# A change to a kernel

A Trainium2 kernel in Tile. Each change is traced through the code before it is run; then its result is given, and at the end why.

## The inputs

From the reference program:

~~~python
D_MODEL = 1024
BATCH = 1
SEQ = 1024
DEPTH = 1
DEC_BATCH = 1
DEC_SEQ = 2048
PAST_LEN = 128
GRID_W = 64
NA_HEADS = 8
NA_HEAD_DIM = 64
NA_WIDTH = NA_HEADS * NA_HEAD_DIM
WIN_R = 8
WIN_C = 16
Q_BLOCK_C = 16
K_BLOCK_C = 32
DN_HEADS = 4
DN_HEAD_DIM = 128
DN_WIDTH = DN_HEADS * DN_HEAD_DIM
CONV_K = 5
CHUNK = 64
N_DIR = 2
EPS = 1e-6
PROJ_SIZES = (3 * NA_WIDTH, NA_WIDTH, 3 * DN_WIDTH, DN_WIDTH, N_DIR * DN_HEADS, N_DIR * DN_HEADS, D_MODEL, D_MODEL)
D_IN = 3 * NA_WIDTH + NA_WIDTH + 3 * DN_WIDTH + DN_WIDTH + 2 * N_DIR * DN_HEADS + 2 * D_MODEL
kernel_name = "hybrid_natten_gdn_encoder"
_drawn_inputs = setup_inputs
def setup_inputs(seed: int = 0) -> dict:
    key = jax.random.key(seed)
    ks = jax.random.split(key, 14)
    nrm = jax.random.normal
    x_prompt = nrm(ks[0], (BATCH, SEQ, D_MODEL), jnp.float32)
    x_sample = nrm(ks[1], (DEC_BATCH, DEC_SEQ, D_MODEL), jnp.float32)
    norm_g = 1.0 + 0.02 * nrm(ks[2], (DEPTH, D_MODEL), jnp.float32)
    w_in = nrm(ks[3], (DEPTH, D_MODEL, D_IN), jnp.float32) * D_MODEL ** -0.5
    attn_q_norm_g = 1.0 + 0.02 * nrm(ks[4], (DEPTH, NA_HEAD_DIM), jnp.float32)
    attn_k_norm_g = 1.0 + 0.02 * nrm(ks[5], (DEPTH, NA_HEAD_DIM), jnp.float32)
    attn_rpb = 0.02 * nrm(ks[6], (DEPTH, NA_HEADS, 2 * WIN_R - 1, 2 * WIN_C - 1), jnp.float32)
    dn_conv_w = nrm(ks[7], (DEPTH, CONV_K, 3 * DN_WIDTH), jnp.float32) * CONV_K ** -0.5
    dn_a_log = jnp.log(jax.random.uniform(ks[8], (DEPTH, N_DIR, DN_HEADS), jnp.float32, minval=1.0, maxval=16.0))
    dt = jnp.exp(jax.random.uniform(ks[9], (DEPTH, N_DIR, DN_HEADS), jnp.float32,
                                    minval=math.log(1e-3), maxval=math.log(1e-1)))
    dn_dt_bias = dt + jnp.log(-jnp.expm1(-dt))
    dn_norm_g = 1.0 + 0.02 * nrm(ks[10], (DEPTH, DN_HEAD_DIM), jnp.float32)
    w_branch_a = nrm(ks[11], (DEPTH, NA_WIDTH, D_MODEL), jnp.float32) * NA_WIDTH ** -0.5
    w_branch_b = nrm(ks[12], (DEPTH, DN_WIDTH, D_MODEL), jnp.float32) * DN_WIDTH ** -0.5
    w_out = nrm(ks[13], (DEPTH, D_MODEL, D_MODEL), jnp.float32) * D_MODEL ** -0.5
    return {"x_prompt": x_prompt, "x_sample": x_sample, "norm_g": norm_g, "w_in": w_in,
            "attn_q_norm_g": attn_q_norm_g, "attn_k_norm_g": attn_k_norm_g, "attn_rpb": attn_rpb,
            "dn_conv_w": dn_conv_w, "dn_a_log": dn_a_log, "dn_dt_bias": dn_dt_bias, "dn_norm_g": dn_norm_g,
            "w_branch_a": w_branch_a, "w_branch_b": w_branch_b, "w_out": w_out}
def setup_inputs(seed=0):
    import zlib
    import numpy as np
    out = dict(_drawn_inputs(seed))
    spreads = {}
    factors = {'norm_g': 5.43,
     'attn_q_norm_g': 8.0,
     'attn_k_norm_g': 8.0,
     'attn_rpb': 112.337,
     'dn_norm_g': 23.926}
    for name, (base, spread) in spreads.items():
        noise = np.random.default_rng([zlib.crc32(name.encode()), seed]).standard_normal(out[name].shape)
        drawn = base * np.exp(spread * noise) if base else spread * noise
        out[name] = __import__('jax').numpy.asarray(drawn.astype(out[name].dtype))
    for name, factor in factors.items():
        out[name] = (out[name] * factor).astype(out[name].dtype)
    return out
~~~

## The kernel

This version passes the check below. Parts that the changes do not touch are left out, as marked.

~~~python
from contextlib import ExitStack
import numpy as np
import concourse.bass as bass
import concourse.tile as tile
from concourse import bass_isa, mybir
F32 = mybir.dt.float32
F16 = mybir.dt.float16
BF16 = mybir.dt.bfloat16
I32 = mybir.dt.int32
AF = mybir.ActivationFunctionType
ALU = mybir.AluOpType
AX = mybir.AxisListType
PSUM = bass.MemoryType.PSUM
# ... lines 14 to 34 left out
def emit(nc, tc, x_prompt, x_sample, norm_g, w_in, attn_q_norm_g, attn_k_norm_g, attn_rpb, dn_conv_w, dn_a_log,
         dn_dt_bias, dn_norm_g, w_branch_a, w_branch_b, w_out, cst, y_prompt, y_sample):
    class Pinned:
        def __init__(self, eng, on=False):
# ... lines 39 to 55 left out
                                          mybir.DependencyInfo(mybir.DependencyClass.NoSync, mybir.DependencyReason.DATA),
                                          reason="order")
                    self.last = i
                return i
            return call
    V, S, G, T, SY = (Pinned(e) for e in (nc.vector, nc.scalar, nc.gpsimd, nc.tensor, nc.sync))
    win = w_in[0]
    def pool(name, bufs=1, side=None, space=None):
        kw = {}
        if space is not None:
            kw["space"] = space
        if side is not None:
            kw["side"] = side
        p = tc.tile_pool(name=name, bufs=bufs, **kw)
        return p, p.__enter__()
    def close(p):
        p.__exit__(None, None, None)
    p_dr, dr = pool("dr", space=DRAM)
    p_cp, cp = pool("cp")
    ident = cp.tile([128, 128], F32, name="ident")
    SY.dma_start(ident, cst[:, 0:128])
    pg = cp.tile([128, 1], F32, name="pg")
    def pow2(m, p, s, k, V=V):
        V.tensor_scalar_max(m, m, 1e-30)
        V.tensor_scalar(p.bitcast(I32), m.bitcast(I32), 0x7F800000, None, op0=ALU.bitwise_and)
        V.tensor_scalar(s.bitcast(I32), p.bitcast(I32), -1.0, float((254 + k) << 23), op0=MUL, op1=ADD)
    def rpow(out, in_, halves, n):
        G.tensor_tensor(out, in_, halves[:, 0:1].to_broadcast([128, n]), op=ALU.pow)
    mhalf = cp.tile([128, 1], F32, name="mhalf")
    G.memset(mhalf, -0.5)
    def allmax(sm, m2, m, ps):
        n = m.shape[1]
        for a in range(0, n, ps[2]):
            c = min(ps[2], n - a)
            pm = ps[0].tile([128, ps[2], 128], F32, name="pm", tag=ps[1])
            for i in range(c):
                T.transpose(pm[:, i], m[:, a + i:a + i + 1].to_broadcast([128, 128]), ident)
            V.tensor_reduce(m2[:, a:a + c], pm[:, 0:c], axis=AX.X, op=MAX)
    def amax(m, t):
        V.tensor_reduce(m, t.rearrange("p k c -> p (k c)"), axis=AX.X, op=MAX, apply_absolute_value=True)
    def whl(hi, lo, st, s):
        S.activation(hi, st, AF.Identity, scale=s)
        V.scalar_tensor_tensor(lo, in0=st, scalar=s, in1=hi, op0=MUL, op1=SUB)
    def gemm(ps, whi, wlo, hh, hl, kt=8, c0=0, c1=128, t0=0, t1=512):
        for k in range(kt):
            T.matmul(ps, whi[:, k, c0:c1], hh[:, k, t0:t1], start=(k == 0), stop=False)
            T.matmul(ps, whi[:, k, c0:c1], hl[:, k, t0:t1], start=False, stop=False)
            T.matmul(ps, wlo[:, k, c0:c1], hh[:, k, t0:t1], start=False, stop=(k == kt - 1))
    HB = BLK // 2
    hdr = [dr.tile([128, 2, 2, 8, HB], F16, name=f"hdr{b}") for b in range(NB)]
    obd = [dr.tile([512, BLK], F32, name=f"obd{b}") for b in range(NB)]
    zad = [dr.tile([512, BLK], F32, name=f"zad{b}") for b in range(NB)]
    szd = [dr.tile([512, BLK], F32, name=f"szd{b}") for b in range(NB)]
    gtd = [dr.tile([16, 128, HB], F32, name=f"gtd{i}") for i in range(2 * NB)]
    blk_src = [x_sample[0, BLK * b:BLK * b + BLK, :] for b in range(4)] + \
              [x_prompt[0, BLK * b:BLK * b + BLK, :] for b in range(2)]
    stk = []
    def opn(*a, **k):
        q, t = pool(*a, **k)
        stk.append(q)
        return t
    abp = cp.tile([128, 8], F32, name="abp")
    pab, po_, sab, so_ = (abp[:, i:i + 1] for i in range(4))
    so4 = abp[:, 7:8]
    wt0 = dr.tile([128, 6 * 1024], F16, name="wt0")
    ud = dr.tile([48, 120, 32], F32, name="ud")
    wod = dr.tile([7, 128, 2, 4, 512], F16, name="wod")
    gg, pq, npq = (cp.tile([128, 1], F32, name=n) for n in ("gg", "pq", "npq"))
    zf = cp.tile([128, 8], F32, name="zf")
    def deltanet():
        SLOTS, UNITS, MOST, FIRST, LAST = 7, 33.5, 3000, (0, 4), (3, 5)
        sm = opn("sm", bufs=4)
        dcp = opn("dcp")
        wdp = opn("wdp", bufs=8)
        slot = opn("slot", bufs=SLOTS)
        wk = opn("wk", bufs=2)
        ps_tr = opn("ps_tr", bufs=2, space=PSUM)
        ps_sc = opn("ps_sc", bufs=3, space=PSUM)
        ps_lv = opn("ps_lv", bufs=1, space=PSUM)
        ps_mm = opn("ps_mm", bufs=2, space=PSUM)
# ... lines 136 to 149 stand in the diff
            for c in cs:
                for x in list(gens[c]):
                    if x[0] <= sn and (most is None or max(V.cost, S.cost) < most):
                        r = next(x[1], "end")
                        if r == "end":
                            gens[c].remove(x)
                        else:
                            x[0] = sn + (r or 1)
        def fill(u):
            while T.cost < u:
                if not next(filler, 0):
                    return
        def step_slot():
            nonlocal sn
            T.cost = V.cost = S.cost = 0.0
            for f, a in later.pop(sn, ()):
                f(*a)
            launch()
            advance("S")
            fill(0.25 * UNITS)
            advance("I")
            fill(0.5 * UNITS)
# ... lines 172 to 180 stand in the diff
            advance("F")
            fill(UNITS)
            sn += 1
        class Tile:
            def __init__(self, kind, i, c, h=0):
                self.kind, self.i, self.c, self.h, self.left, self.w, self.w_, self.half = kind, i, c, h, 12, None, None, 0
        GT = [(GA, GB)[i % 2] + 128 * (i // 2) for i in range(16)]
        gtile = iter([Tile("g", i, c) for i, c in enumerate(GT)])
        OFF = (0, 0, 0, 0, 3, 5, 7, 9)
        streams = [[Tile("r", i, c + 128 * h, h) for h in range(4)] for i, c in ((1, KB), (0, QB), (2, VB))]
        streams += [[Tile("z", i, c + 128 * h, h) for h in range(4)] for i, c in enumerate((ZB, ZA))]
        streams += [[next(gtile) for _ in range(4)] for _ in range(3)]
        for s in streams[:4]:
            s.append(next(gtile))
        tiles = [t for p in range(5) for s in streams for t in s[p:p + 1]]
        NT = len(tiles)
        for n, t in enumerate(tiles):
            t.n = n
        wsc, wfc = (dcp.tile([128, NT + 5], F32, name=n) for n in ("wsc", "wfc"))
        wm2 = dcp.tile([128, NT + 20, 2], F32, name="wm2")
        WD = 1
        c1 = dcp.tile([128, 8], F32, name="c1")
        gs, fba, dng, gm, dngz = c1[:, 0:1], c1[:, 1:2], c1[:, 2:3], c1[:, 3:4], c1[:, 4:8]
        grow = slot.tile([128, D], F32, name="grow", tag="KQ")
# ... lines 205 to 211 stand in the diff
        cw = dcp.tile([128, 60], F32, name="cw")
        nal = dcp.tile([128, 8], F32, name="nal")
        dtb = dcp.tile([128, 8], F32, name="dtb")
        def small():
            cwr = wk.tile([60, 128], F32, name="cwr", tag="gr", bufs=1)
            SY.dma_start(cwr, dn_conv_w[0].rearrange("t (g p) -> (t g) p", p=128))
            SY.dma_start(mask_, cst[:, 128:384])
            SY.dma_start(dng, dn_norm_g[0].rearrange("(p o) -> p o", o=1))
            SY.dma_start(nal, dn_a_log.rearrange("o d h -> o (d h)").to_broadcast([128, 8]))
            SY.dma_start(dtb, dn_dt_bias.rearrange("o d h -> o (d h)").to_broadcast([128, 8]))
            yield
            V.tensor_copy(mask.rearrange("p a b -> p (a b)"), mask_)
            cw_ps = ps_tr.tile([128, 512], F32, name="cw_ps", tag="tr")
            T.transpose(cw_ps[:, :60], cwr, ident[:60, :60])
            V.tensor_scalar_mul(cw, cw_ps[:, :60], 2.0)
            S.activation(nal, nal, AF.Exp)
            V.tensor_scalar_mul(nal, nal, -1.0)
        halves, rel = {}, {}
        def load_x(g):
            xt = slot.tile([128, D], F32, name="xt", tag="IT")
            SY.dma_start(xt, blk_src[g // 4][128 * (g % 4):128 * (g % 4) + 128, :])
            return xt
        def rms(xt):
            jk = slot.tile([128, D], BF16, name="jk", tag="Vt")
            ss = sm.tile([128, 2], F32, name="ss")
            ss, rs = ss[:, 0:1], ss[:, 1:2]
            S.activation(jk, xt, AF.Square, accum_out=ss)
            G.tensor_scalar(ss, ss, 1.0 / D, EPS, op0=MUL, op1=ADD)
            G.tensor_tensor(rs, ss, mhalf, op=ALU.pow)
            G.tensor_scalar(rs, rs, gs, 512.0, op0=MUL, op1=MUL)
            return rs
        def normalise(xt, rs):
            V.scalar_tensor_tensor(xt, in0=xt, scalar=rs, in1=grow, op0=MUL, op1=MUL)
        def transposed(xt, hh, t0):
            pts = []
            for half in range(2):
                pt = ps_sc.tile([128, 4, 128], F32, name="pt", tag="sc")
                for j in range(4):
                    k = 4 * half + j
                    T.transpose(pt[:, j, :], xt[:, 128 * k:128 * k + 128], ident)
                pts.append(pt)
                S.activation(hh[:, 4 * half:4 * half + 4, t0:t0 + 128], pt, AF.Copy)
            return pts
        def low_part(pts, hh, hl, t0):
            for half, pt in enumerate(pts):
                ks = slice(4 * half, 4 * half + 4)
                V.tensor_tensor(hl[:, ks, t0:t0 + 128], pt, hh[:, ks, t0:t0 + 128], op=SUB)
        def half_tiles():
            return tuple(hp.tile([128, 8, HB], F16, name=n) for n in ("hh", "hl"))
        ahead = []
        def rows():
            def group(g):
                if x2:
                    xt, rs = x2.pop(0)
                else:
                    xt = load_x(g)
                    yield 2
                    rs = rms(xt)
                    yield
                normalise(xt, rs)
                yield
                ahead.append((g, xt))
            for g in range(2, 24):
                while len(gens["H"]) + len(ahead) + len(live) > 4:
                    yield
                go("H", group(g))
                if g > 3:
                    yield
        def rows_h():
            for n in range(1, 12):
                while n > 1 and rel.get(n - 2, sn) >= sn:
                    yield
                t = half_tiles()
                b, j = divmod(n, 2)
                for i in range(2):
                    while not ahead:
                        yield
                    g, xt = ahead.pop(0)
                    pts = transposed(xt, t[0], 128 * i)
                    end(low_part, pts, *t, 128 * i)
# ... lines 292 to 297 left out
        def factors(a, b, ts):
# ... lines 299 to 304 left out
            for c in range(0, n, 4):
                pm = ps_tr.tile([128, 4, 128], F32, name="pm", tag="tr")
                for i in range(c, min(c + 4, n)):
                    T.transpose(pm[:, i - c], m[:, i:i + 1].to_broadcast([128, 128]), ident)
                pms.append(pm)
# ... lines 310 to 333 left out
        def staged(src, k):
            n = src.shape[0] // 256
            st = wk.tile([128, n, src.shape[1]], F32, name="wst", tag="xt", bufs=2)
# ... lines 337 to 358 left out
        wba = [dcp.tile([128, 8, 16], F16, name=f"wba{i}") for i in range(2)]
# ... lines 360 to 374 left out
        sb = wk.tile([128, 8, 16], F32, name="sb", tag="raw1")
        fba_ = []
        def beta_weights():
# ... lines 378 to 381 left out
            at(1, fba_.append, 1)
        def bias_table():
# ... lines 384 to 387 left out
            rp = wk.tile([120, 64], F32, name="rp", tag="gr", bufs=1)
# ... lines 389 to 404 left out
            for ct, off in enumerate((0, -8, -16)):
# ... lines 406 to 412 left out
        def weights(k):
# ... lines 414 to 419 left out
            extra = list(enumerate(extra, NT + 1))
# ... lines 421 to 458 left out
            outs.append(1)
# ... lines 460 to 464 left out
            for j, c in enumerate((QA, KA, VA)):
# ... lines 466 to 470 left out
                for i, st in enumerate(sts):
# ... lines 472 to 476 left out
        def out_blocks(k):
            def low(out, x, hi):
                V.scalar_tensor_tensor(out, in0=x, scalar=so4, in1=hi, op0=MUL, op1=SUB)
            for i in range(k, 16, 2):
                p, q = divmod(i, 4)
                st = wk.tile([128, 4, 128], F32, name="wst", tag="raw1", bufs=2)
                for j, (a, b) in enumerate(((0, 1), (0, 0), (1, 0), (1, 1))):
# ... lines 484 to 486 left out
                hi, lo = (wk.tile([128, 7, 128], F16, name="wos", tag=t, bufs=2) for t in ("raw0", "raw2"))
# ... lines 488 to 497 left out
                for j, t in enumerate((hi, lo)):
# ... lines 499 to 502 left out
        ba = dcp.tile([128, 8, 16], F32, name="ba")
# ... lines 504 to 508 left out
        def full(*f):
            zs.append(f)
            if not banks:
                for f in zs:
                    f[0](*f[1:])
                zs.clear()
# ... lines 515 to 529 left out
        def evacuate(t, n, pp):
            b, j = divmod(n, 2)
            f = wfc[:, t.n:t.n + 1]
            if t.kind == "r":
                if j == 0:
                    raws[t.h, b, t.i] = wk.tile([128, BLK + 4], F32, name=f"raw{t.i}")
# ... lines 536 to 540 left out
            th = wk.tile([128, HB], F32, name="thz", bufs=3)
# ... lines 542 to 551 left out
            zq.append(z)
            at(1, z)
        def raw_tables(n, hj):
            pb = halfbank()[:, 0:32].rearrange("p (a b) -> p a b", a=2)
            for c in range(2):
                cs = slice(128 * c, 128 * c + 128)
                for k in range(8):
                    T.matmul(pb[:, c, :], hj[0][:, k, cs], wba[0][:, k, :], start=(k == 0), stop=False)
                    T.matmul(pb[:, c, :], hj[0][:, k, cs], wba[1][:, k, :], start=False, stop=False)
                    T.matmul(pb[:, c, :], hj[1][:, k, cs], wba[0][:, k, :], start=False, stop=(k == 7))
# ... lines 562 to 567 left out
        def products():
            work, nxt, tabled = [], 0, 0
            while work or nxt < 60:
                while len(work) < 2 and nxt in halves:
                    act = []
                    for s, off in zip(streams, OFF):
                        i, r = divmod(nxt - off, 12)
                        if nxt >= off and i < len(s):
                            act.append((s[i], 12 - r))
                    if nxt < 12:
                        act.insert(0 if nxt % 2 else len(act), None)
                    work.append((nxt, halves.pop(nxt), act))
# ... lines 580 to 598 left out
                else:
                    t = x[0]
                    pp = halfbank()
                    for k in range(8):
                        T.matmul(pp, t.w[:, 0, k], hj[0][:, k], start=(k == 0), stop=False)
                        yield 1
                        T.matmul(pp, t.w[:, 0, k], hj[1][:, k], start=False, stop=False)
                        yield 1
                        T.matmul(pp, t.w[:, 1, k], hj[0][:, k], start=False, stop=(k == 7))
# ... lines 608 to 614 left out
        def tables(u):
            be, al = ba[:, :, 0:8], ba[:, :, 8:16]
            def tl(name, bufs=3):
                return wk.tile([128, 8, 8], F32, name=name, bufs=bufs)
# ... lines 619 to 629 left out
            tabs.append(t)
# ... lines 631 to 645 left out
            pc = ps_tr.tile([128, 2, 8, 8], F32, name="pc", tag="tr")
            T.matmul(pc[:, 0, :, 0:4], tri[:, 0, :], q[:, :, 0:4], start=True, stop=True)
            T.matmul(pc[:, 0, :, 4:8], tri[:, 1, :], q[:, :, 4:8], start=True, stop=True)
            T.matmul(pc[:, 1, :, :], tri[:, 2, :], q, start=True, stop=True)
# ... lines 650 to 658 left out
            pr = ps_tr.tile([128, 128], F32, name="pr", tag="tr")
            T.transpose(pr[:64, :], gc.rearrange("p a b -> p (a b)"), ident)
            gr = wk.tile([64, 128], F32, name="gr", tag="gr", bufs=1)
# ... lines 662 to 689 left out
        def operands(h, b):
# ... lines 691 to 709 left out
            def decays():
# ... lines 711 to 724 left out
                dec.append(1)
# ... lines 726 to 743 left out
            ptk = ps_tr.tile([128, 4, 128], F32, name="ptk", tag="tr")
            for c in range(4):
                T.transpose(ptk[:, c, :], sk[:, c, :], ident)
            nk = wk.tile([128, 4], F32, name="rqk", bufs=4)
# ... lines 748 to 761 left out
            pt = ps_tr.tile([128, 4, 128], F32, name="ptk2", tag="tr")
            for c in range(4):
                T.transpose(pt[:, c, :], o.kh[:, c, :], ident)
            S.activation(o.KQ[:, :, 0, :], pt, AF.Copy)
# ... lines 766 to 768 left out
            pn = ps_tr.tile([128, 4, 8], F32, name="pn", tag="tr")
            for c in range(4):
                T.matmul(pn[:, c, :], flat(rqt)[:, c, :], ones, start=True, stop=True)
            nq = wk.tile([128, 4], F32, name="rqk", bufs=4)
# ... lines 773 to 780 left out
            pt = ps_tr.tile([128, 4, 128], F32, name="ptv", tag="tr")
            for c in range(4):
                T.transpose(pt[:, c, :], sv[:, c, :], ident)
            S.activation(o.V, pt, AF.Copy, scale=0.5)
# ... lines 785 to 788 left out
            for c2 in range(2):
                gq = ps_tr.tile([128, 2, 2, 128], F32, name="gq", tag="tr")
                for j in range(2):
                    c = 2 * c2 + j
                    T.matmul(gq[:, j].rearrange("p a b -> p (a b)"), o.KQ[:, c, 0, :],
# ... lines 794 to 812 left out
        def mm32(out, lhsT, rhs, r, c):
            T.matmul(out, lhsT, rhs, start=True, stop=True, tile_position=(32 * r, 32 * c))
        def inverse(h, it):
# ... lines 816 to 818 left out
            X = wk.tile([128, 1056], F32, name="X", bufs=1)
            U = wk.tile([128, 1024], F32, name="YT", bufs=1)
            W = wk.tile([128, 704], F32, name="Yo", bufs=1)
# ... lines 822 to 827 left out
            S.activation(Xr[32:64], Ur[32:64].rearrange("p r k -> p k r"), AF.Copy)
# ... lines 829 to 831 left out
            GD = U[:, 0:256].rearrange("p (b c i) -> p b c i", b=4, c=8)
            A16 = U[:, 256:512].rearrange("p (c i) -> p c i", c=16)
            tmp = U[:, 512:1024]
            Y = W[:, 0:512].rearrange("p (c i) -> p c i", c=16)
            T1 = W[:, 512:640].rearrange("p (c i) -> p c i", c=8)
            O8 = W[:, 640:704].rearrange("p (c i) -> p c i", c=8)
            T8 = T1[:, :, 0:8]
            G.memset(U[:, 0:512], 0.0)
            G.memset(U[:, 0:256].rearrange("p (b r) -> p b r", b=4)[:, :, 0:64:9], 1.0)
            G.memset(Y[:, 0:12, 16:32], 0.0)
            yield
            Xb = X.rearrange("p (b r) -> p b r", b=4)
            def mulsum(out, x, y, n):
                t = tmp[:, 0:n[0] * n[1] * n[2]].rearrange("p (a b c) -> p a b c", a=n[0], b=n[1])
                V.tensor_tensor(t, x, y, op=MUL)
                V.tensor_reduce(out, t, axis=AX.X, op=ADD)
            for i in range(6, -1, -1):
                n = 8 - i
                mulsum(GD[:, :, i:, i], GD[:, :, i:, i:], Xb[:, :, None, 33 * i:32 * i + 8].to_broadcast([128, 4, n, n]), (4, n, n))
                if i in (4, 2, 0):
                    yield
            for h2 in range(2):
                S.activation(A16[:, 8 * h2:8 * h2 + 8, 8 * h2:8 * h2 + 8], GD[:, h2], AF.Copy)
                for q in range(2):
                    ps, cs = slice(64 * q, 64 * q + 64), slice(8 + 4 * h2, 12 + 4 * h2)
                    S.activation(Y[ps, cs, 16 + 8 * h2:24 + 8 * h2], GD[ps, 2 + h2, q::2, :], AF.Copy)
            for h2 in (1, 0):
                mulsum(T8, Xr[:, None, 16 * h2:16 * h2 + 8, 16 * h2 + 8:16 * h2 + 16].to_broadcast([128, 8, 8, 8]),
                       GD[:, 2 * h2 + 1, :, None, :].to_broadcast([128, 8, 8, 8]), (8, 8, 8))
                mulsum(O8 if h2 else A16[:, 8:16, 0:8], T8[:, :, None, :].to_broadcast([128, 8, 8, 8]),
                       GD[:, 2 * h2, None, :, :].rearrange("p o k i -> p o i k").to_broadcast([128, 8, 8, 8]), (8, 8, 8))
                yield
                if h2:
                    for q in range(2):
                        ps = slice(64 * q, 64 * q + 64)
                        S.activation(Y[ps, 12:16, 16:24], O8[ps, q::2, :], AF.Copy)
            for q in range(2):
                ps = slice(64 * q, 64 * q + 64)
                S.activation(Y[ps, 0:8, 0:16], A16[ps, q::2, :], AF.Copy)
            for n, (c0, nc_, nk) in enumerate(((0, 4, 8), (4, 2, 16), (6, 2, 16))):
                mulsum(T1[:, c0:c0 + nc_, :], Xr[:, None, 0:16, 16:16 + nk].to_broadcast([128, nc_, 16, nk]),
                       Y[:, 8 + c0:8 + c0 + nc_, None, 16:16 + nk].to_broadcast([128, nc_, 16, nk]), (nc_, 16, nk))
                if n:
                    yield
            for n, (c0, nc_, i0) in enumerate(((0, 8, 8), (0, 4, 0), (4, 4, 0))):
                mulsum(Y[:, 8 + c0:8 + c0 + nc_, i0:i0 + 8],
                       T1[:, c0:c0 + nc_, None, i0:16].to_broadcast([128, nc_, 8, 16 - i0]),
                       A16[:, None, i0:16, i0:i0 + 8].rearrange("p o k i -> p o i k").to_broadcast([128, nc_, 8, 16 - i0]),
                       (nc_, 8, 16 - i0))
                if n:
                    yield
            for d in range(2):
                for par in range(2):
                    p0 = 64 * par + 32 * d
                    SY.dma_start(rd[d].rearrange("c b (r2 two) k -> two (c b) r2 k", two=2)[par], Y[p0:p0 + 32])
            yield 1
            RR = wk.tile([128, 2, 512], F32, name="RR", tag="X", bufs=1)
            Rc, Rt = (RR[:, q].rearrange("p (d c k) -> p d c k", d=2, c=8) for q in range(2))
            SY.dma_start(Rc, rd.rearrange("d c b r k -> (b r) (d c) k").rearrange("p (d c) k -> p d c k", d=2))
            yield 2
            V.transpose(RR[:, 1], RR[:, 0])
            sl = lambda b: slice(32 * b, 32 * b + 32)
            parts = []
            for order in ((0, 0), (1, 1)), ((0, 1), (1, 0)):
                l = []
                for bi, d in order:
                    u = K()
                    u.d, u.E = d, ob[bi].P[:, d]
                    u.Pd, u.Qd = ((Rt, Rc)[x][:, d, 4 * bi:4 * bi + 4, :] for x in (d, 1 - d))
                    u.pairs = ((0, 1), (2, 3)) if d == 0 else ((1, 0), (3, 2))
                    u.qa, u.qb = u.pairs[0] if d == 0 else u.pairs[1]
                    u.A = 0 if d == 0 else 64
                    u.B = 64 - u.A
                    l.append(u)
                parts.append(l)
            for l in parts:
                for u in l:
                    for b in range(4):
                        if b % 2:
                            S.activation(u.E[sl(b), :, sl(b)], u.Pd[sl(b)], AF.Copy)
# ... lines 912 to 970 stand in the diff
        SS = {}
        def chain(h, prompt, d):
            blocks = [4, 5] if prompt else [0, 1, 2, 3]
            if d:
                blocks.reverse()
            cs = [(b, c) for b in blocks for c in (range(4) if d == 0 else range(3, -1, -1))]
            e, key = 4 * d + h, (prompt, d)
            for n, (b, c) in enumerate(cs):
                while (h, b // 2) not in invdone:
                    yield
                o = obs[h, b]
                tb, c8 = o.tb, 4 * o.bi + c
                col = lambda t: t[:, c8, e:e + 1]
                P, IT = o.P[:, d], o.IT[:, d]
                first_chunk, last_chunk, first_visit = n == 0, n == len(cs) - 1, d == o.d0
                while not first_visit and not o.seen[o.d0] & 1 << c:
                    yield
                M = o.P[:, o.d0, c, :]
                pk = ps_sc.tile([128, 4, 128], F32, name="pk", tag="sc")
                t = wk.tile([128, 128], F32, name="t", bufs=3)
                if not first_chunk:
                    S0 = SS[key]
                    T.matmul(pk[:, 0], o.KQ[:, c, 0, :], S0, start=True, stop=True)
                    T.matmul(pk[:, 1], o.KQ[:, c, 1, :], S0, start=True, stop=True)
                    V.scalar_tensor_tensor(t, in0=pk[:, 0], scalar=col(tb.egc), in1=o.V[:, c, :], op0=MUL, op1=SUB)
                else:
                    S.activation(t, o.V[:, c, :], AF.Copy, scale=-1.0)
                yield
                T.matmul(pk[:, 0], P[:, c, :], t, start=True, stop=True)
                if not last_chunk:
                    vn2 = wk.tile([128, 128], F32, name="vn2", bufs=3)
                    S.activation(vn2, pk[:, 0], AF.Identity, scale=col(tb.nbeg))
                vn = wk.tile([128, 128], F32, name="vn", bufs=3)
                S.activation(vn, pk[:, 0], AF.Identity, scale=col(tb.nbeta))
                if not first_chunk and first_visit:
                    S.activation(M, pk[:, 1], AF.Identity, scale=col(tb.egc))
                yield
                if not last_chunk:
                    T.matmul(pk[:, 2], o.kh[:, c, :], vn2, start=True, stop=True)
                T.matmul(pk[:, 3], IT[:, c, :], vn, start=True, stop=True)
                if first_chunk:
                    SS[key] = wk.tile([128, 128], F32, name=f"S{int(prompt)}{d}", bufs=1)
                    V.tensor_copy(SS[key], pk[:, 2])
                elif not last_chunk:
                    V.scalar_tensor_tensor(S0, in0=S0, scalar=col(tb.egl), in1=pk[:, 2], op0=MUL, op1=ADD)
                if not first_chunk and not first_visit:
                    V.scalar_tensor_tensor(M, in0=pk[:, 1], scalar=col(tb.egc), in1=M, op0=MUL, op1=ADD)
                if first_chunk and first_visit:
                    V.tensor_copy(M, pk[:, 3])
                else:
                    V.tensor_tensor(M, M, pk[:, 3], op=ADD)
                o.seen[d] |= 1 << c
                if o.seen == [15, 15]:
                    go("F", finish(o))
                yield
            chains[0] -= 1
        def finish(o):
            M = o.P[:, o.d0]
            ss = sm.tile([128, 4], F32, name="ssf", bufs=2)
            yield
            for c in range(4):
                S.activation(o.P[:, 1 - o.d0, c, :], M[:, c, :], AF.Square, accum_out=ss[:, c:c + 1])
            yield
            a = sm.tile([128, 4], F32, name="af", bufs=4)
            G.tensor_tensor(a, ss, o.rq, op=MUL)
            G.tensor_tensor(a, a, o.rq, op=MUL)
            G.tensor_scalar(a, a, 1.0 / 128, EPS, op0=MUL, op1=ADD)
            rpow(a, a, mhalf, 4)
            G.tensor_tensor(a, a, o.rq, op=MUL)
            yield 2
            for c in range(4):
                S.activation(M[:, c, :], M[:, c, :], AF.Identity, scale=a[:, c:c + 1])
            yield
            pt = ps_tr.tile([128, 4, 128], F32, name="ptf", tag="tr")
            for c in range(4):
                T.transpose(pt[:, c, :], M[:, c, :], ident)
            ot = M.rearrange("p c t -> p (c t)")
            S.activation(ot, pt.rearrange("p c t -> p (c t)"), AF.Identity, scale=dngz[:, o.h:o.h + 1])
            yield
            SY.dma_start(obd[o.b][128 * o.h:128 * o.h + 128, :], ot)
# ... lines 1051 to 1055 left out
        def launch():
# ... lines 1057 to 1073 left out
            if len(outs) == 1 and len(convdone) == 72:
                outs.append(1)
# ... lines 1076 to 1078 left out
            if n_bias and len(rel) > 24:
                go("W", bias_table())
                n_bias.clear()
# ... lines 1082 to 1084 left out
        for e in (T, V, S, G, SY):
# ... lines 1086 to 1095 left out
        V.tensor_reduce(gm, grow, axis=AX.X, op=MAX, apply_absolute_value=True)
# ... lines 1097 to 1108 left out
        pts.append(transposed(xs[1], t0[0], 128))
# ... lines 1110 to 1120 left out
        prologue.clear()
# ... lines 1122 to 1139 left out
        while 59 not in rel or any(todo.values()) or any(gens.values()) or later:
            step_slot()
        for e in (T, V, S, G, SY):
# ... lines 1143 to 1159 left out
    wk = opn("nwk", bufs=2)
# ... lines 1161 to 1167 left out
    def bias_tile(h, rt):
        nr = 16 if rt == 1 else 12
        bt = wk.tile([128, 3, nr * 32], F32, name="bt", tag="bt", bufs=BTB)
# ... lines 1171 to 1192 left out
    def pair_scales(w, V):
        fs = []
        for j in range(3):
            fs.append(sm.tile([128, 1], F32, name=f"fn{j}", bufs=2))
# ... lines 1197 to 1233 left out
    def next_pair(w):
        def done(j):
            def f(p):
                w.p[j] = p
                if j == 2:
                    pair_scales(w, VP)
            return f
        for j, c in enumerate((QA, KA, VA)):
            load_weights(XS[j], win[:, c + 128 * w.hp:c + 128 * w.hp + 128], w.hi[:, j], w.lo[:, j], done(j))
    TP, VP, SP = Pinned(T, PIN & 1), Pinned(V, PIN & 2), Pinned(S, PIN & 4)
# ... lines 1244 to 1255 left out
    def proj_parts(w, b, t, pp):
        qs = ne.tile([128, 384], F32, name="qs", bufs=QSB)
        SP.activation(qs, pp, AF.Copy, scale=2.0 ** -20)
# ... lines 1259 to 1261 left out
        SP.activation(vt[:, 0], qs[:, 256:384], AF.Copy)
# ... lines 1263 to 1273 left out
        def scale(ss):
            G.tensor_tensor(sq, qs[:, 0:256].rearrange("p (a b) -> p a b", a=4),
                            ss[:, :, None].to_broadcast([128, 4, 64]), op=MUL)
            w.sq.append(sq.rearrange("p a b -> p (a b)"))
# ... lines 1278 to 1280 left out
    def proj_tr(w, b, t2):
# ... lines 1282 to 1296 left out
        def high():
            SP.activation(qv(qh), pq_, AF.Identity, scale=gg)
            SP.activation(kh[:, bs], pt[:, 1], AF.Copy)
# ... lines 1300 to 1311 left out
    def unit_scores(u):
        w, b, cb = u.w, u.b, u.cb
# ... lines 1314 to 1316 left out
        u.kc = min(max(16 * cb - 8, 0), 32)
        if cb == 0:
            w.Os = wk.tile([128, 4, 128], F32, name="Os")
        u.Os = w.Os
        u.vw = wk.tile([128, 4, 256], F16, name="vw", bufs=4)
# ... lines 1322 to 1326 left out
        for n, (a, c) in enumerate(((0, 0), (0, 1), (1, 0))):
            for hd in range(2):
                hs = slice(64 * hd, 64 * hd + 64)
                TP.matmul(pS[hd][:, 0:N], qg[a][hs, 128 * cb:128 * cb + 128],
                          kg[c][hs, u.kr - rows0:u.kr - rows0 + u.nr, u.kc:u.kc + 32], start=(n == 0), stop=(n == 2))
        u.Sb = [wk.tile([128, 512], F32, name="Sb", bufs=SBB) for _ in range(2)]
        mx = sm.tile([128, 2], F32, name="mx")
        for hd in range(2):
            VP.tensor_tensor_reduce(out=u.Sb[hd][:, 0:N], in0=pS[hd][:, 0:N], in1=w.bts[hd][:, (0, 1, 1, 2)[cb], :], scale=1.0,
# ... lines 1336 to 1344 left out
    def unit_transpose(u, hd):
        w, N = u.w, 32 * u.nr
        if hd == 0:
            u.ph = [wk.tile([128, 512], F16, name="ph", bufs=PHB) for _ in range(2)]
            u.pl = [wk.tile([128, 512], F16, name="pl", bufs=PHB) for _ in range(2)]
            u.pT = [None, None]
        u.pT[hd] = pT = ps_T.tile([128, 512], F32, name="pT", tag="T")
        for j in range(u.nr // 4):
            TP.transpose(pT[:, 128 * j:128 * j + 128], u.Sb[hd][:, 128 * j:128 * j + 128], ident)
        SP.activation(u.ph[hd][:, 0:N], pT[:, 0:N], AF.Copy)
# ... lines 1355 to 1369 left out
    def unit_out(u):
        os = u.Os[:, u.cb].rearrange("p (h e) -> p h e", h=2)
        for hd in range(2):
            SP.activation(os[:, hd], u.po[:, hd, 1], AF.Identity, scale=u.rs[:, hd:hd + 1])
    def unit_sum(u):
        os = u.Os[:, u.cb].rearrange("p (h e) -> p h e", h=2)
        for hd in range(2):
            VP.scalar_tensor_tensor(os[:, hd], in0=u.po[:, hd, 0], scalar=u.rs[:, hd:hd + 1], in1=os[:, hd], op0=MUL, op1=ADD)
    def block_out(u):
        pO = ps_Q.tile([128, BLK], F32, name="pO", tag="Q")
        for cb in range(4):
            TP.transpose(pO.rearrange("p (r c) -> p r c", c=64)[:, :, 16 * cb:16 * cb + 16], u.Os[:, cb], ident)
        dst = lambda d: d[u.b][128 * u.w.hp:128 * u.w.hp + 128, :]
        ot = wk.tile([128, BLK], F32, name="otn", bufs=OTB)
# ... lines 1384 to 1407 left out
    for k in (slice(0, 4), slice(4, 8)):
        for i, t in enumerate((w.hi, w.lo)):
# ... lines 1410 to 1453 left out
    def parts(hi, lo, src, s):
        SP.activation(hi, src, AF.Identity, scale=s)
        VP.scalar_tensor_tensor(lo, in0=src, scalar=s, in1=hi, op0=MUL, op1=SUB)
    def merged(c, m):
        c.m = []
        for p in range(4):
            th = c.th[p // 2][:, 2 * (p % 2):2 * (p % 2) + 2]
            for e in range(2):
# ... lines 1462 to 1471 left out
                posts.append((gated, th[:, e], y))
            posts.append((blocks, c, m, p, th[:, :, 0], th[:, :, 1]))
# ... lines 1474 to 1476 left out
    def blocks(c, m, p, u, v):
# ... lines 1478 to 1483 left out
        splits.append((c, m, p, l, q))
# ... lines 1485 to 1488 left out
    def split(n):
        for _ in range(n):
            c, m, p, l, q = splits.pop(0)
            t = m(p)
            c.m.append((t[:, 0], t[:, 1]))
            for d, x in ((slice(0, 2), l[:, :, 0]), (slice(2, 3), l[:, 1:2, 1]), (slice(3, 7), q)):
                x_ = t[:, :, d] if len(x.shape) == 3 else t[:, :, d].rearrange("p i (a b) t -> p i a b t", a=2)
                parts(x_[:, 0], x_[:, 1], x, 2.0 ** -28)
    def output(c):
# ... lines 1498 to 1502 left out
        xt = [wk.tile([128, 2, 512], F32, name="xo", tag="st", bufs=4) for t in range(2)]
# ... lines 1504 to 1518 left out
        u = wk.tile([128, 2, 512], F32, name="u", tag="st", bufs=4)
# ... lines 1520 to 1553 left out
    units, B, C, E, sn, done, ripe = [], [], [], [], 0, 0, 0
    later = {}
    def at(n, eng, f, *a):
        later.setdefault((sn + n, eng), []).append((f, a))
    def run(eng):
        for f, a in later.pop((sn, eng), ()):
# ... lines 1560 to 1563 left out
    def slot(mm):
# ... lines 1565 to 1577 left out
        t = B.pop(0)[1] if B and B[0][0] <= sn else None
# ... lines 1579 to 1585 left out
        if t:
            C.append(t)
        run("dve1")
        post()
        for u in E:
            unit_exp(u)
        E.clear()
        if out and out.cb == 3:
# ... lines 1594 to 1596 left out
        if units and units[0][0] <= sn:
            u = units.pop(0)[1]
            unit_scores(u)
            E.append(u)
            B.append((sn + 2, u))
# ... lines 1602 to 1610 left out
    wkm = lambda p: wk.tile([128, 2, 7, 128], F16, name="mm", bufs=4)
    def begin(i, ns):
        cs_.append(chunk(i))
# ... lines 1614 to 1618 left out
    for hp_ in range(4):
# ... lines 1620 to 1624 left out
        for b, ats in ((4, ()), (5, (5, 4)), (0, ()), (1, (0,)), (2, (1,)), (3, (2, 3))):
# ... lines 1626 to 1636 left out
            for a in ats:
                for cb in range(4):
                    u = K()
                    u.w, u.b, u.cb = w, a, cb
                    units.append((sn + LA, u))
# ... lines 1642 to 1651 left out
    while units or B or C or later:
# ... lines 1653 to 1661 left out
    wk = opn("pwk", bufs=2)
# ... lines 1663 to 1669 left out
    def run_merged(g, ps):
        for n, _ in enumerate(g, 1):
# ... lines 1672 to 1679 left out
    for n in range(12):
        ps = cs_[n + 2].steps if n == 0 else iter(())
        if 0 < n < 10:
            cs_.append(chunk(order[n + 2]))
# ... lines 1684 to 1688 left out
        for k, _ in enumerate(output(cs_[n])):
# ... lines 1690 to 1717 left out
~~~

## The check

Each version is built for the chip and then run in the instruction-level simulator with its race detector on. The run must end, and the outputs must be finite and agree with the reference within bounds. A version can fail by a data race, a semaphore race, a deadlock, NaN or inf, wrong values, a read of memory that it has not written, or a refusal by the build. The simulator fills memory that was never written with NaN and refuses most reads of bytes that still belong to an earlier tile. Tile gives a tile its slot at its first write; tiles of one tag take their slots in the order in which the code first writes them, while other ready work may be reordered; a deadlock over slots is found when the kernel is built.

## Change 1, to the kernel above

~~~diff
--- before.py
+++ after.py
@@ -136,14 +136,12 @@
         hp = opn("hp", bufs=2, side="right")
         TR = (ps_tr, "tr", 4)
         sn = 0
-        later, mids, ends_ = {}, [], []
+        later, ends_ = {}, []
         gens = {c: [] for c in "SOIFHW"}
         def at(n, f, *a):
             later.setdefault(sn + n, []).append((f, a))
         def end(f, *a):
             ends_.append((f, a))
-        def mid(f, *a):
-            mids.append((f, a))
         def go(c, g):
             gens[c].append([sn, g])
         def advance(cs, most=None):
@@ -172,9 +170,6 @@
             advance("WH")
             advance("O", MOST)
             fill(0.75 * UNITS)
-            for f, a in mids:
-                f(*a)
-            mids.clear()
             for f, a in ends_:
                 f(*a)
             ends_.clear()
@@ -205,7 +200,7 @@
         mask = dcp.tile([128, 2, 128], BF16, name="mask")
         mask_ = slot.tile([128, 256], F32, name="mask_", tag="IT")
         ones = dcp.tile([128, 8], F32, name="ones")
-        Q64 = dcp.tile([128, 4, 64], F32, name="Q64")
+        Q64 = dcp.tile([128, 2, 4, 64], F32, name="Q64")
         G.memset(ones, 1.0)
         G.memset(wm2, 0.0)
         G.memset(Q64, 0.0)
@@ -912,59 +907,58 @@
                         else:
                             V.tensor_copy(u.E[sl(b), :, sl(b)], u.Pd[sl(b)])
             yield
-            def level1(l, lv, Z):
+            lv = ps_lv.tile([128, 4, 4, 32], F32, name="lv", tag="lv")
+            ZZ = wk.tile([128, 768], F32, name="ZZ", tag="YT", bufs=1)
+            Z = ZZ[:, 0:256].rearrange("p (n c k) -> p n c k", n=2, c=4)
+            Z2 = ZZ[:, 256:768].rearrange("p (n c k) -> p n c k", n=2, c=4)
+            def known(n, l):
+                for u in l:
+                    ca, cb = 32 * u.qa - u.A, 32 * u.qb - u.A
+                    V.tensor_copy(Q64[sl(u.qa), n, :, ca:ca + 32], u.Qd[sl(u.qa)])
+                    V.tensor_copy(Q64[sl(u.qb), n, :, cb:cb + 32], u.Qd[sl(u.qb)])
+            for n, l in enumerate(parts):
                 for c in range(4):
                     for u in l:
                         for (a, b) in u.pairs:
-                            mm32(lv[sl(b), 0, c, :], u.E[sl(a), c, sl(b)], u.Qd[sl(a), c, :], a, b)
-                S.activation(Z, lv[:, 0], AF.Copy)
-                for u in l:
-                    ca, cb = 32 * u.qa - u.A, 32 * u.qb - u.A
-                    V.tensor_copy(Q64[sl(u.qa), :, ca:ca + 32], u.Qd[sl(u.qa)])
-                    V.tensor_copy(Q64[sl(u.qb), :, cb:cb + 32], u.Qd[sl(u.qb)])
-            def level2(l, lv, Z):
+                            mm32(lv[sl(b), n, c, :], u.E[sl(a), c, sl(b)], u.Qd[sl(a), c, :], a, b)
+            S.activation(Z, lv[:, 0:2], AF.Copy)
+            known(0, parts[0])
+            yield
+            for n, l in enumerate(parts):
                 for c in range(4):
                     for u in l:
-                        mm32(lv[sl(u.qb), 2, c, :], u.Pd[sl(u.qb), c, :], Z[sl(u.qb), c, :], u.qb, u.qb)
-                for u in l:
-                    ca = 32 * u.qa - u.A
-                    S.activation(Q64[sl(u.qb), :, ca:ca + 32], lv[sl(u.qb), 2], AF.Copy)
-            def level2e(l, lv, Z):
+                        mm32(lv[sl(u.qb), n, c, :], u.Pd[sl(u.qb), c, :], Z[sl(u.qb), n, c, :], u.qb, u.qb)
                 for c in range(4):
                     for u in l:
                         for (a, b) in u.pairs:
-                            mm32(lv[sl(a), 1, c, :], Z[sl(b), c, :], u.Pd[sl(b), c, :], b, a)
+                            mm32(lv[sl(a), 2 + n, c, :], Z[sl(b), n, c, :], u.Pd[sl(b), c, :], b, a)
+            for u in parts[0]:
+                ca = 32 * u.qa - u.A
+                S.activation(Q64[sl(u.qb), :, :, ca:ca + 32], lv[sl(u.qb), 0:2], AF.Copy)
+            for n, l in enumerate(parts):
                 for u in l:
                     for (a, b) in u.pairs:
-                        S.activation(u.E[sl(a), :, sl(b)], lv[sl(a), 1], AF.Copy)
-            def level3(l, Z2):
-                lv = ps_tr.tile([128, 4, 64], F32, name="lv3", tag="tr")
+                        (S.activation if n else V.tensor_copy)(u.E[sl(a), :, sl(b)], lv[sl(a), 2 + n], *((AF.Copy,) if n else ()))
+            known(1, parts[1])
+            yield
+            lv3 = ps_tr.tile([128, 2, 4, 64], F32, name="lv3", tag="tr")
+            for n, l in enumerate(parts):
                 for c in range(4):
                     for u in l:
                         A, B = u.A, u.B
-                        T.matmul(lv[B:B + 64, c, :], u.E[A:A + 64, c, B:B + 64], Q64[A:A + 64, c, :], start=True, stop=True)
-                V.tensor_copy(Z2, lv)
-            def level4(l, Z2):
-                lv = ps_tr.tile([128, 4, 64], F32, name="lv4", tag="tr")
+                        T.matmul(lv3[B:B + 64, n, c, :], u.E[A:A + 64, c, B:B + 64], Q64[A:A + 64, n, c, :], start=True, stop=True)
+            V.tensor_copy(Z2, lv3)
+            yield
+            lv4 = ps_tr.tile([128, 2, 4, 64], F32, name="lv4", tag="tr")
+            for n, l in enumerate(parts):
                 for c in range(4):
                     for u in l:
                         A, B = u.A, u.B
-                        T.matmul(lv[A:A + 64, c, :], Z2[B:B + 64, c, :], u.E[B:B + 64, c, B:B + 64], start=True, stop=True)
+                        T.matmul(lv4[A:A + 64, n, c, :], Z2[B:B + 64, n, c, :], u.E[B:B + 64, c, B:B + 64], start=True, stop=True)
+            for n, l in enumerate(parts):
                 for u in l:
-                    V.tensor_copy(u.E[u.A:u.A + 64, :, u.B:u.B + 64], lv[u.A:u.A + 64])
-            for l in parts:
-                Z = wk.tile([128, 4, 32], F32, name="Z", bufs=1)
-                lv = ps_lv.tile([128, 4, 4, 32], F32, name="lv", tag="lv")
-                level1(l, lv, Z)
-                yield
-                level2(l, lv, Z)
-                mid(level2e, l, lv, Z)
-                yield
-                Z2 = wk.tile([128, 4, 64], F32, name="Z2", bufs=1)
-                level3(l, Z2)
-                yield
-                level4(l, Z2)
-                yield
+                    V.tensor_copy(u.E[u.A:u.A + 64, :, u.B:u.B + 64], lv4[u.A:u.A + 64, n])
+            yield
             invdone[h, it] = True
             invbusy[0] = False
         visits, live, chains = {}, set(), [0]
~~~

### Trace

1. The diff, hunk by hunk.
- Hunks 1 and 2: the list `mids`, the helper `mid` and its drain loop in `step_slot` go.
- Hunk 3: `Q64` grows from [128, 4, 64] to [128, 2, 4, 64] fp32 in `dcp`.
- Hunk 4: the per-part loop over level1 to level4 becomes four merged stages over both parts, index `n`. There is one `lv` (pool `ps_lv`, tag "lv"). `Z` and `Z2` become views of a new tile `ZZ` [128, 768] in `wk`, tag "YT", bufs=1. `lv3` and `lv4` become [128, 2, 4, 64] in `ps_tr`, tag "tr". `known` fills `Q64`. The level2e matmuls follow the level2 matmuls directly.

2. The units. For d=0: pairs ((0,1),(2,3)), qa=0, qb=1, A=0, B=64. For d=1: pairs ((1,0),(3,2)), `pairs[1]` gives qa=3, qb=2, A=64, B=0. `parts[0]` is (bi 0, d 0), (bi 1, d 1). `parts[1]` is (bi 0, d 1), (bi 1, d 0).

3. Shapes and space. `lv` is 4·4·32·4 B = 2048 B, exactly one PSUM bank. Each `lv[:, n]` is 512 B inside it. `lv3` and `lv4` are 2·4·64·4 = 2048 B, one bank each, the size of other "tr" tiles such as `ptk`. `ZZ` is 3072 B under the 4096 B of `U`, so tag "YT" does not grow. `Z` is 256 = 2·4·32 and `Z2` is 512 = 2·4·64 elements, matching `lv[:, 0:2]` and `lv3`. `Q64` adds 1024 B. The old tags "Z" (512 B) and "Z2" (1024 B) at bufs=1 vanish, so SBUF use falls.

4. Does `ZZ` on tag "YT" deadlock or hit live data? `U` holds `GD`, `A16` and `tmp`. Its last readers are the final `mulsum` calls into `Y`, which precede the `rd` DMAs. `ZZ` is first written by `S.activation(Z, lv[:, 0:2], AF.Copy)`, later in the same generator, and no view of `U` appears after it. The next `U` waits for `Z2`'s last reader, the `lv4` matmuls, which are issued before `invbusy[0] = False`. The launch test on `invbusy` is left out. On the printed lines the release precedes each request.

5. Level 1. `mm32(lv[sl(b), n, c, :], u.E[sl(a), c, sl(b)], u.Qd[sl(a), c, :], a, b)` has row tile a and column tile b. For n=0 and each c the (row, column) sequence is (0,1), (2,3), (1,0), (3,2). For n=1 it is (1,0), (3,2), (0,1), (2,3). Per output quadrant the row tile is fixed: quadrant 1 from row 0, 3 from row 2, 0 from row 1, 2 from row 3, for both n. No quadrant sees two row tiles, including at the seam n=0,c=3 to n=1,c=0. All four quadrants of `lv[:, 0:2]` are written for all c, so the copy into `Z` reads written bytes only.

6. Level 2 against level 1. `mm32(lv[sl(u.qb), n, c, :], ..., Z[sl(u.qb), n, c, :], u.qb, u.qb)` overwrites `lv[:, n]` from rows 1 and 2, different from level 1's rows for those quadrants. These matmuls read `Z`, which ScalarE writes after all level-1 matmuls complete, so a cross-engine semaphore separates them. Each has `start=True, stop=True`, so cleared bits only cause overwrites and no partial sum is lost.

7. The removed block. In the old code `level2` ended with `S.activation(Q64[...], lv[sl(u.qb), 2], AF.Copy)`, and `level2e` was deferred by `mid`. In trace order the bank saw: level-2 matmuls, ScalarE reads, level-2e matmuls. Tile serializes same-bank pairs of two engines within a tensor, so ScalarE waited for the level-2 matmuls, and the level-2e matmuls waited for ScalarE on quadrants 1 and 2. That chain of waits goes with the reordering: the ScalarE read now comes after both matmul groups.

8. The new TensorE neighbours, n=0. Level 2 issues (row, quadrant): (1,1), (2,2) for c=0..3, eight matmuls into `lv[:, 0]`. Then `mm32(lv[sl(a), 2 + n, c, :], Z[sl(b), n, c, :], u.Pd[sl(b), c, :], b, a)` has row b and quadrant a. For c=0: (1,0), (3,2), (0,1), (2,3). Quadrant 2 is written from row tile 2 at level 2, c=3, and two instructions later from row tile 3. Quadrant 1 is written from row 1, then from row 0. All of these land in the one bank of `lv`.

9. Does anything order these writes? Both groups depend on the same `Z` and `RR`, ready before the first level-2 matmul. No other engine touches `lv` between them, and no `yield` stands between the two `c` loops. Tile gives two TensorE instructions on a bank queue order only. The Trainium skill, "TensorE: Matmul & The Clock Gate", states that matmuls start and end in program order but that different row tiles run concurrently, a few ns apart. The Trainium skill, "PSUM — Partial Sum Buffer", states that two writes from different row tiles of one tiling mode into one bank × quadrant raise the collision error at four or more fp32 columns. These matmuls write 32 columns. The byte ranges differ (0–511 and 1024–1535), but the rule goes by bank × quadrant, not by address.

10. The seam to n=1. Level 2e of n=0 ends at c=3 with (1,0), (3,2), (0,1), (2,3). Level 2 of n=1 starts with d=1, (2,2), then (1,1). Quadrant 2 goes from row 3 to row 2, and quadrant 1 from row 0 to row 1, again with no semaphore. The pattern repeats into level 2e of n=1, in every call of `inverse`.

11. `Q64` values. For d=0, ca=0 and cb=32. For d=1, ca=32 and cb=0, so both parts use the same places by d. The single loop over `parts[0]` copies `lv[sl(u.qb), 0:2]` into `Q64[sl(u.qb), :, :, ca:ca+32]` for both n: quadrant 1 columns 0:32, quadrant 2 columns 32:64. `known(1, ...)` writes the diagonal blocks: quadrant 1 at 32:64, quadrant 2 at 0:32, disjoint from those copies. The remaining blocks keep the zero of `G.memset(Q64, 0.0)`. `known(1)` precedes the `lv3` matmuls that read it.

12. Copies into `u.E`. For n=0, `V.tensor_copy` reads one PSUM input on the same quadrant as its output, which is legal. VectorE and ScalarE both read `lv`, a two-engine pair that Tile serializes. The four `u.E` are distinct by (bi, d).

13. Levels 3 and 4. `lv3[B:B+64]` comes from rows A: d=0 always writes partitions 64–127 from rows 0–63, d=1 the reverse, for both n. In `lv4` each half likewise has one row tile. Both tiles are fully written before their copies, and `Z2` reaches the `lv4` matmuls through VectorE. Each tile is written and read within one stage, so the two "tr" slots are not held across a `yield`.

14. Weighing. Space, tags, coverage and values close in steps 3 to 6 and 11 to 13. The one fault is in steps 8 to 10: TensorE writes from different row tiles into one bank and quadrant of `lv`, with queue order only, after the ScalarE read that separated them moved below both groups. It is present on every schedule that keeps these matmuls adjacent, from the first `inverse`. The forecast is a PSUM bank conflict, reported as a data race. A refusal by the builder on the same lines is the lesser alternative.

Verdict before the run: it fails with a data race (chance of passing: 17 in 100).

### Result

The version failed with a data race.

~~~text
PsumBankConflict: PSUM bank conflict (core 0): PE WRITE(lv_3729) and the earlier PE WRITE(lv_3729) both use PSUM bank 5, partitions 64-95, and nothing orders them: the earlier instruction is PE instruction #4346 and engine PE is only synchronized with PE instructions through #4338. PSUM collision: two Tensor Engine matmuls from different row tiles (stationary operands at SBUF partitions 64 and 96, tiling mode 32x32) write the same PSUM bank quadrant (partitions 64-95 and 64-95) without ordering. The PE array runs different row tiles of one tiling mode concurrently; on trn2 this is NRT error 1004 (PSUM_COLLISION) at 4 or more fp32 columns per matmul and silently wrong sums at 1-2 columns.
Prior Instruction I-3786 :  PE Matmult out=[dt.float32@lv_3729_set+32864:[[512, 32], [1, 32]]] in=[dt.float32@ZZ_3730_set+49248:[[768, 32], [1, 32]], dt.float32@RR_3524_set+66016:[[1024, 32], [1, 32]]] start_tensor_calc=True stop_tensor_calc=True tile_size=(32, 32) tile_position=(64, 64) 
Current Instruction I-3788 :  PE Matmult out=[dt.float32@lv_3729_set+33024:[[512, 32], [1, 32]]] in=[dt.float32@RR_3524_set+98816:[[1024, 32], [1, 32]], dt.float32@ZZ_3730_set+73728:[[768, 32], [1, 32]]] start_tensor_calc=True stop_tensor_calc=True tile_size=(32, 32) tile_position=(96, 64) 
~~~

## Trying a fix

Step 8 found this: I-3786, tile position (64, 64), is level 2 at n=0, c=3; I-3788, position (96, 64), is level 2e at c=0. Both write partitions 64-95 of `lv`. The ScalarE reads of `lv[:, 0:2]` must again stand between the two groups, for both parts.

~~~diff
--- before.py
+++ after.py
@@ -929,11 +929,12 @@
                     for u in l:
                         mm32(lv[sl(u.qb), n, c, :], u.Pd[sl(u.qb), c, :], Z[sl(u.qb), n, c, :], u.qb, u.qb)
+            for u in parts[0]:
+                ca = 32 * u.qa - u.A
+                S.activation(Q64[sl(u.qb), :, :, ca:ca + 32], lv[sl(u.qb), 0:2], AF.Copy)
+            for n, l in enumerate(parts):
                 for c in range(4):
                     for u in l:
                         for (a, b) in u.pairs:
                             mm32(lv[sl(a), 2 + n, c, :], Z[sl(b), n, c, :], u.Pd[sl(b), c, :], b, a)
-            for u in parts[0]:
-                ca = 32 * u.qa - u.A
-                S.activation(Q64[sl(u.qb), :, :, ca:ca + 32], lv[sl(u.qb), 0:2], AF.Copy)
             for n, l in enumerate(parts):
                 for u in l:
~~~

Each ScalarE read waits for both parts' level-2 matmuls on its quadrant, and the level-2e writes wait for that read, since Tile serializes two engines in one bank. Within each group every quadrant keeps one row tile, so the seam between parts closes too. No tile, byte or yield is added. The remaining risk is a hidden fault in the merged stages or their changed slot timing, which looks small. Chance of passing: 87 in 100.

The patched version passed the check.

The run confirms that the ScalarE copies between the groups order level 2 before level 2e in `lv`, and that no other fault shows in the merged stages; the patched version was not run on a chip. The patch cures the fault. It gives up the direct succession of the two matmul groups and the change's per-part interleaving of them; the four merged stages stay.

## Why change 1 failed

The deciding rule is in the message and in the Trainium skill, "PSUM — Partial Sum Buffer": two row tiles of one tiling mode must not write one bank × quadrant unordered, whatever the columns. In the earlier kernel the ScalarE copy from `lv[sl(u.qb), 2]` into `Q64` stood between both groups; the change moved it below them.

The fault is real on the chip too: that page reports error 1004 at four or more fp32 columns per matmul. It also quotes a vendor guide that forbids different row tiles a whole shared bank at one time, which is stricter than the message's quadrant test. The patched version still has different row tiles writing different quadrants of `lv`, as the earlier kernel has, and a simulator pass does not settle that.

The trace in hindsight. Step 8 decided it: it named the quadrant and both row tiles of the reported pair. Step 7 gave the lost ScalarE wait, and step 9 the rule. These three hold.

Step 4 rested on the left-out test of `invbusy`; the patched version keeps `ZZ` on tag "YT" and passes, which settles that doubt for the build. The first result removes step 14's alternative of a refusal by the builder. The quadrant 1 pair of step 8 and the seam of step 10 were not reported, since the message names one pair only. In the patched version the ScalarE read separates the quadrant 1 pair, and the seam is gone, because both parts finish level 2 before either starts level 2e. Step 14's "from the first `inverse`" is likely but not named by the message.

To carry over. When a change merges or reorders tiled matmuls that share a PSUM tile, list the row tile that writes each bank × quadrant in issue order. Wherever the row tile changes within one tiling mode, look for a wait or an explicit drain, or a separate bank, especially where a ScalarE or VectorE read that stood between the groups has moved.
